# A change to a kernel

A Trainium2 kernel in Tile. Each change is traced through the code before it is run; then its result is given, and at the end why.

## The inputs

From the reference program:

~~~python
D_MODEL = 1024
BATCH = 1
SEQ = 256
DEPTH = 2
DEC_BATCH = 8
DEC_SEQ = 1
PAST_LEN = 1024
PAGE_SIZE = 128
N_A_LAYERS = DEPTH // 2
N_B_LAYERS = DEPTH - N_A_LAYERS
SSM_GROUP = 16
N_SSM_GROUPS = D_MODEL // SSM_GROUP
SSM_STATE = 64
DT_MIN = 1e-3
DT_MAX = 1e-1
DIL_WINDOWS = (128, 512, 2048)
DIL_RATES = (1, 4, 16)
N_DIL = 3
HEADS_PER_GROUP = 8
HEAD_DIM = 64
ATTN_WIDTH = HEADS_PER_GROUP * HEAD_DIM
D_FF = 2816
EPS = 1e-6
NEG = -1e30
kernel_name = 'yoco_s5_dilated_alibi_macaron'
~~~

The reference program's inputs, by name, type and shape:

~~~text
x_prompt: float32 [1, 256, 1024]
x_sample: float32 [8, 1, 1024]
state_ssm_re: float32 [1, 8, 64, 64]
state_ssm_im: float32 [1, 8, 64, 64]
cache_kv_w128: float32 [8, 128, 2, 8, 64]
cache_kv_w512: float32 [8, 512, 2, 8, 64]
cache_kv_w2048: float32 [8, 1024, 2, 8, 64]
norm_ffn1: float32 [2, 1024]
ffn1_w_in: float32 [2, 1024, 5632]
ffn1_w_out: float32 [2, 2816, 1024]
norm_mix: float32 [2, 1024]
norm_ffn2: float32 [2, 1024]
ffn2_w_in: float32 [2, 1024, 5632]
ffn2_w_out: float32 [2, 2816, 1024]
norm_kv: float32 [1024]
norm_final: float32 [1024]
ssm_log_dt: float32 [1, 64]
ssm_lambda_re: float32 [1, 64, 64]
ssm_lambda_im: float32 [1, 64, 64]
ssm_b_re: float32 [1, 64, 64, 16]
ssm_b_im: float32 [1, 64, 64, 16]
ssm_c_re: float32 [1, 64, 16, 64]
ssm_c_im: float32 [1, 64, 16, 64]
ssm_d: float32 [1, 64, 16]
glu_w: float32 [1, 1024, 2048]
glu_b: float32 [1, 2048]
attn_w_q: float32 [1, 1024, 1536]
attn_w_kv: float32 [1024, 3072]
attn_w_o: float32 [1, 512, 1024]
~~~

## The kernel

This version passes the check below. Parts that the changes do not touch are left out, as marked.

~~~python
import math
import numpy as np
import concourse.bass as bass
from concourse import mybir
F32 = mybir.dt.float32
F32R = mybir.dt.float32r
I32 = mybir.dt.int32
AF = mybir.ActivationFunctionType
ALU = mybir.AluOpType
AX = mybir.AxisListType
PSUM = bass.MemoryType.PSUM
P = 128
KC = 8
NPR = 256
NS = 8
N = NPR + NS
HC = 22
GP = 32
EPS = 1e-6
DIL = (1, 4, 16)
NCACHE = (128, 128, 64)
NKEY = (129, 129, 65)
THIRDS = ((0, 8), (8, 15), (15, 22))
KVQ = (('k', 0), ('q', 0), ('k', 1), ('q', 1), ('q', 2), ('k', 2), ('k', 3), ('q', 3), ('v', 0), ('v', 1), ('v', 2), ('v', 3))
PARTS = ((5.5, 'scores', 0, 1), (5.5, 'sample_q', 0), (6, 'scores', 0, 0), (6.5, 'probs', 0, 0), (7.5, 'norms', 0, 0),
         (8, 'probs', 0, 1), (8, 'sample_scores', 0, 1), (8, 'sample_scores', 0, 0), (8.5, 'turn', 0, 0, 0),
         (9, 'turn', 0, 0, 2), (9, 'load_k', 1), (10, 'norms', 0, 1), (10.5, 'turn', 0, 1, 0), (10.5, 'turn', 0, 0, 1),
         (11.5, 'scores', 1, 0), (12, 'probs', 1, 0), (12, 'turn', 0, 1, 2), (12.5, 'norms', 1, 0), (13, 'turn', 0, 1, 1),
         (13.5, 'scores', 1, 1), (13.5, 'probs', 1, 1), (13.5, 'sample_q', 1), (14, 'sample_scores', 1, 0),
         (14, 'sample_scores', 1, 1), (14, 'load_k', 2), (15, 'norms', 1, 1), (15.5, 'turn', 1, 1, 0),
         (15.5, 'turn', 1, 1, 1), (15.5, 'turn', 1, 0, 0), (16.5, 'turn', 1, 0, 2), (17.5, 'turn', 1, 1, 2),
         (18, 'scores', 2, 1), (18.5, 'probs', 2, 1), (18.5, 'sample_q', 2), (19, 'turn', 1, 0, 1), (19.5, 'scores', 2, 0),
         (20, 'sample_scores', 2, 1), (20, 'norms', 2, 1), (20, 'sample_scores', 2, 0), (20.5, 'load_k', 3),
         (21, 'probs', 2, 0), (23, 'norms', 2, 0), (24, 'turn', 2, 0, 0), (24, 'turn', 2, 0, 1), (24, 'sample_q', 3),
         (24.5, 'turn', 2, 0, 2), (24.5, 'scores', 3, 0), (25, 'sample_scores', 3, 1), (25, 'probs', 3, 0),
         (25, 'sample_scores', 3, 0), (25, 'turn', 2, 1, 0), (26, 'turn', 2, 1, 1), (26, 'turn', 2, 1, 2),
         (26, 'scores', 3, 1), (26, 'probs', 3, 1), (26, 'tokens', 0, 0), (26.5, 'tokens', 0, 1), (27, 'norms', 3, 0),
         (27.5, 'tokens', 0, 2), (27.5, 'sample_probs'), (28, 'sample_norms'), (28, 'values', 0), (28.5, 'tokens', 1, 0),
         (28.5, 'turn', 3, 0, 0), (28.5, 'sample_turn', 0), (28.5, 'turn', 3, 0, 2), (29, 'sample_new'),
         (29.5, 'sample_turn', 1), (29.5, 'sample_values', 0), (30, 'tokens', 1, 1), (30, 'load_v', 1, 1),
         (30.5, 'tokens', 1, 2), (31, 'norms', 3, 1), (31.5, 'turn', 3, 1, 0), (31.5, 'high'), (31.5, 'turn', 3, 0, 1),
         (32, 'turn', 3, 1, 1), (32, 'tokens', 2, 0), (32.5, 'values', 1), (33, 'sample_values', 1), (33, 'tokens', 2, 2),
         (33.5, 'tokens', 2, 1), (33.5, 'high'), (34, 'high'), (34.5, 'sample_out', 0, 1, 2), (34.5, 'tokens', 3, 0),
         (35, 'values', 2), (36, 'high'), (36.5, 'tokens', 3, 1), (37, 'turn', 3, 1, 2), (37.5, 'sample_out', 3),
         (37.5, 'tokens', 3, 2), (38, 'values', 3))
WO = 3
POOL_LOWS = (2, 3, 5, 6, 7, 8, 9, 12, 14, 17, 22, 23, 25, 28, 29, 30, 31, 33, 36, 37, 39, 40, 42)
PARAM_STEPS = 12
WARM0 = 12
NBLK = 4 * (2 * HC * KC + HC * KC) + 16 * KC + 12 * KC + 24 * KC + 8 * 4
def weight_plan():
    plan = []
    def ffn(which, layer):
        for a, b in THIRDS:
            for i in range(a, b):
                for c in (i, HC + i):
                    plan.append((which + "_w_in", layer, [(k, c) for k in range(KC)]))
            for o in range(KC):
                plan.append((which + "_w_out", layer, [(k, o) for k in range(a, b)]))
    ffn("ffn1", 0)
    for k in range(0, KC, 2):
        plan.append(("glu_w", 0, [(k + i, c) for i in range(2) for c in (0, 8, 1, 9)]))
    for o in range(2, KC):
        for c in (o, 8 + o):
            plan.append(("glu_w", 0, [(k, c) for k in range(KC)]))
    ffn("ffn2", 0)
    ffn("ffn1", 1)
    for kind, j in KVQ:
        for g in range(3):
            c = 4 * g + j if kind == "q" else 8 * g + (4 if kind == "v" else 0) + j
            plan.append(("attn_w_q" if kind == "q" else "attn_w_kv", 0, [(k, c) for k in range(KC)]))
    for o in range(0, KC, 2):
# ... lines 73 to 75 left out
class Program:
    def __init__(self, tc, I, O):
        self.tc, self.nc, self.I, self.O = tc, tc.nc, I, O
# ... lines 79 to 92 left out
    def name(self, s):
        self.uid += 1
        return f"{s}_{self.uid}"
    def T(self, pool, shape, tag, dt=F32, bufs=1):
        return pool.tile(list(shape), dt, tag=tag, name=self.name(tag), bufs=bufs)
    def bank(self, tag):
        return self.ps.tile([P, 512], F32, tag=tag, bufs=self.psb[tag], name=self.name(tag))
    def ts(self, out, a, s1, op0, s2=None, op1=None, eng=None):
        e = eng or self.nc.vector
        if op1 is None:
            e.tensor_scalar(out=out, in0=a, scalar1=s1, scalar2=None, op0=op0)
        else:
            e.tensor_scalar(out=out, in0=a, scalar1=s1, scalar2=s2, op0=op0, op1=op1)
    def stt(self, out, a, s, b, op0, op1):
        self.nc.vector.scalar_tensor_tensor(out=out, in0=a, scalar=s, in1=b, op0=op0, op1=op1)
    def tt(self, out, a, b, op, eng=None):
        (eng or self.nc.vector).tensor_tensor(out=out, in0=a, in1=b, op=op)
    def mul(self, out, a, b, eng=None):
        self.tt(out, a, b, ALU.mult, eng)
    def add(self, out, a, b, eng=None):
        self.tt(out, a, b, ALU.add, eng)
    def sub(self, out, a, b, eng=None):
        self.tt(out, a, b, ALU.subtract, eng)
    def load(self):
        n = len(self.raws)
        if n == len(self.plan):
            return
        m = len(self.plan[n][2])
        raw = self.T(self.wp, [P, 1024], "wraw", bufs=3)
        src = self.I["w"][self.woff * P * P:(self.woff + m) * P * P]
        self.nc.sync.dma_start(raw[:, :m * P], src.rearrange("(p f) -> p f", p=P))
        self.woff += m
        self.raws.append(raw)
    def high(self):
        n = len(self.conv)
        if n == len(self.plan):
            return
        m = len(self.plan[n][2]) * P
        if self.plan[n][0] == "attn_w_o":
            x = self.T(self.kv, [P, 2, 1024], "vc", F32R, bufs=4)
# ... lines 133 to 139 left out
    def low(self, n=None):
        while self.todo and (n is None or n > 0):
            self.sub(*self.todo.pop(0), eng=self.nc.gpsimd if self.lows in self.pool_lows else None)
            self.load()
            self.lows += 1
            n = None if n is None else n - 1
    def slab(self, name, layer, blocks, ahead=0):
        n = self.used
        assert self.plan[n] == (name, layer, blocks), (self.plan[n], name, layer, blocks)
        self.used += 1
        self.low(n + 1 - self.lows - ahead)
        return self.conv[n]
    def mm3(self, out, blk, act, first, last):
        nc = self.nc
        wh, wl = blk
        ah, al = act
        nc.tensor.matmul(out, wh, ah, start=first, stop=False)
        nc.tensor.matmul(out, wh, al, start=False, stop=False)
        nc.tensor.matmul(out, wl, ah, start=False, stop=last)
    def block(self, name, layer, c, acts, k0=0, tag="mm"):
        w = self.slab(name, layer, [(k0 + k, c) for k in range(len(acts))])
        pt = self.bank(tag)
        for k, a in enumerate(acts):
            self.mm3(pt[:, :N], w[k], a, k == 0, k == len(acts) - 1)
        self.high()
        return pt
    def pair(self, specs, acts, tag="mm", between=None, at=0):
        n = len(acts)
        mm = self.nc.tensor.matmul
        ws = [self.slab(name, layer, [(k0 + k, c) for k in range(n)], i) for i, (name, layer, c, k0) in enumerate(specs)]
        pts = [self.bank(tag)[:, :N] for _ in specs]
        for pt, w in zip(pts, ws):
            for k in range(n - 1):
                mm(pt, w[k][0], acts[k][0], start=(k == 0), stop=False)
                mm(pt, w[k][0], acts[k][1], start=False, stop=False)
        for pt, w in zip(pts, ws):
            for k in range(n - 1):
                mm(pt, w[k][1], acts[k][0], start=False, stop=False)
                if between is not None and pt is pts[at // 8] and k == at % 8:
                    between()
            self.mm3(pt, w[n - 1], acts[n - 1], False, True)
            self.high()
        return pts
    def flush(self):
        for fn in self.due:
            fn()
        self.due = []
    def split(self, pool, tag, src, scale=None, mid=None):
# ... lines 188 to 195 left out
        else:
            nc.scalar.activation(hi, src, AF.Copy, scale=scale)
            self.due.append(lambda: self.stt(lo, src, scale, hi.bitcast(F32), ALU.mult, ALU.subtract))
        return hi, lo
    def square(self, c, tag="sq"):
        nc = self.nc
        if c == 0:
            self.ss = [self.T(self.wk, [P, N], "ss")]
            nc.scalar.activation(self.ss[0], self.h[0], AF.Square)
            return
        sq = self.T(self.wk, [P, N], tag, bufs=1 if tag == "sq" else 2)
        if c == KC - 1:
            self.mul(sq, self.h[c], self.h[c])
            self.ss.append(sq)
        else:
            nc.scalar.activation(sq, self.h[c], AF.Square)
            self.add(self.ss[0], self.ss[0], sq, nc.gpsimd)
    def rsqrt(self, r, v, n, mid=None):
        m = n // 2
        cut = (slice(0, m), slice(m, n))
        a = self.T(self.wk, [P, n], "t1", bufs=2)
        b = self.T(self.wk, [P, n], "t2", bufs=2)
        def both(fn):
            for c in cut:
                fn(r[:, c], v[:, c], a[:, c], b[:, c])
        both(lambda r, v, a, b: self.ts(r.bitcast(I32), v.bitcast(I32), -0.5, ALU.mult, float(0x5F3759DF), ALU.add))
        both(lambda r, v, a, b: self.mul(a, r, r))
        both(lambda r, v, a, b: self.mul(a, a, v))
        both(lambda r, v, a, b: self.stt(b, a, -10.0 / 3.0, a, ALU.add, ALU.mult))
        if mid is not None:
            mid()
        both(lambda r, v, a, b: self.stt(r, b, 5.0, r, ALU.add, ALU.mult))
        both(lambda r, v, a, b: self.mul(a, r, r))
        both(lambda r, v, a, b: self.stt(a, a, -0.5 * 0.375 ** 3, v, ALU.mult, ALU.mult))
        both(lambda r, v, a, b: self.stt(r, a, 1.5 * 0.375, r, ALU.add, ALU.mult))
    def stat(self):
        pt = self.bank("aux")
        n = len(self.ss)
        for i, x in enumerate(self.ss):
            w = self.ones if x.dtype == F32R else self.ones.bitcast(F32)
            self.nc.tensor.matmul(pt[:, :N], w, x, start=(i == 0), stop=(i == n - 1))
        return pt
    def total(self):
        ss, sq = self.ss
        self.stt(ss, ss, KC * EPS, sq, ALU.add, ALU.add)
        self.ss = [ss]
    def parts(self):
        ss, sq = self.ss
        hi = self.T(self.wk, [P, N], "t1", F32R, bufs=2)
        lo = self.T(self.wk, [P, N], "t2", F32R, bufs=2)
        self.stt(hi, ss, KC * EPS, sq, ALU.add, ALU.add)
        self.total()
        self.sub(lo, ss, hi.bitcast(F32))
        self.ss = [hi, lo]
    def norm(self, tag="r", pool=None, pt=None, mid=None):
        if pt is None:
            pt = self.stat()
        r = self.T(pool or self.wk, [P, N], tag)
        self.rsqrt(r, pt[:, :N], N, mid)
        return r
    def hg(self, c, which, tag="hg"):
        g = self.gains[:, which, c:c + 1]
        return self.split(self.act, f"{tag}{c}", self.h[c], g)
# ... lines 259 to 315 left out
    def build(self):
        tc, nc, I = self.tc, self.nc, self.I
        self.psb = {"mm": 4, "aux": 4}
        with (
            tc.tile_pool(name="const", bufs=1) as self.cp,
            tc.tile_pool(name="weights", bufs=1) as self.wp,
            tc.tile_pool(name="acts", bufs=1) as self.act,
            tc.tile_pool(name="work", bufs=1) as self.wk,
            tc.tile_pool(name="ps", bufs=1, space=PSUM) as self.ps,
            tc.manual_schedule(),
        ):
            nc.scalar.preload_act_table(AF.Silu)
            self.gains = self.cp.tile([P, 8, KC], F32, name="gains")
            self.hx = [self.act.tile([P, KC // 2, N], F32, name=f"h{k}") for k in range(2)]
            self.h = [self.hx[c // 4][:, c % 4] for c in range(KC)]
            def load_x(c):
                nc.sync.dma_start(self.hx[c // 4][:, c % 4:c % 4 + 2], I["x"][:, c:c + 2])
            self.ones = self.cp.tile([P, P], F32R, name="ones")
# ... lines 334 to 336 left out
            self.ident = self.cp.tile([P, P], F32, name="ident")
            with tc.tile_pool(name="s5", bufs=1) as self.s5:
                self.prm = self.s5.tile([P, 3, GP], F32, name="prm")
# ... lines 340 to 358 left out
                def square(c):
                    nc.scalar.activation(sq[c], self.h[c], AF.Square)
                def add(a, b):
                    self.add(sq[a], sq[a], sq[b])
# ... lines 363 to 384 left out
                def post(o):
                    self.square(o)
                    if o in (2, 3):
                        self.s5_up(o - 2)
# ... lines 389 to 393 left out
            with tc.tile_pool(name="kvp", bufs=1) as self.kv:
                def post(o):
                    self.square(o)
                    nxt.append(self.hg(o, 3))
                def fill():
                    for _ in range(4):
                        yield
                    for o in range(KC):
                        yield
                        kvt.append(self.split(self.kv, f"hkv{o}", self.h[o], self.gains[:, 4, o:o + 1]))
                        yield
                        self.flush()
                    while True:
                        yield
                        self.fetch(1)
                def norm(**k):
                    self.rkv = self.norm("rkv", self.kv, **k)
                    return self.rkv
                self.ffn("ffn2", 0, hg, post, self.norm)
                hg, nxt2 = nxt, []
                def post(o):
                    self.square(o)
                    nxt2.append(self.hg(o, 5))
# ... lines 417 to 419 left out
            def post(o):
                self.square(o)
                if o == 0:
                    self.ts(self.ss[0], self.ss[0], KC * EPS, ALU.add, eng=nc.gpsimd)
                nc.scalar.activation(self.h[o], self.h[o], AF.Copy, scale=self.gains[:, 7, o:o + 1])
# ... lines 425 to 431 left out
    def s5_load(self):
        nc, I, s5 = self.nc, self.I, self.s5
        self.G = [s5.tile([P, GP, 4, 32], F32, name=f"G{j}") for j in range(2)]
        self.Tm = s5.tile([P, GP, 4, 32], F32, name="Tm")
        self.glub = s5.tile([P, 16], F32, name="glub")
        nc.sync.dma_start(self.glub, I["glub"])
        self.s0 = s5.tile([P, 2, GP, NS], F32, name="s0")
        nc.sync.dma_start(self.s0, I["s0"])
        self.fins = s5.tile([P, 2, GP, NS], F32, name="fins")
        self.inj = [s5.tile([P, GP, P], F32, name=f"inj{j}") for j in range(2)]
        self.rot = [s5.tile([P, GP, 64], F32, name=f"rot{j}") for j in range(2)]
        self.fin = s5.tile([P, 2, GP], F32, name="fin")
        self.ap = [s5.tile([P, GP, 5], F32, name=f"ap{j}") for j in range(2)]
        self.mag4 = s5.tile([P, GP], F32, name="mag4")
        self.ur = [None] * KC
    def fma(self, out, a, s, b, op0, op1, eng):
        self.ts(out, a, s, op0, eng=eng)
        self.tt(out, out, b, op1, eng)
# ... lines 450 to 459 left out
        self.ts(c, c, 1.0, ALU.add, eng=e)
        self.ts(a.bitcast(I32), b, 127.0, ALU.add, 8388608.0, ALU.mult, e)
        self.mul(out, c, a, e)
    def wrap(self, y, x, shift, add, tmp, e):
        C1, C2, C3 = 6.28125, 1.93500518798828125e-3, 3.01991598195675e-7
        k, z = tmp
        self.ts(k, x, 1.0 / (2 * math.pi), ALU.mult, shift, ALU.add, e)
        self.ts(k, k, 12582912.0, ALU.add, eng=e)
        self.ts(k, k, -12582912.0, ALU.add, eng=e)
        self.fma(y, k, -C1, x, ALU.mult, ALU.add, e)
        self.fma(z, k, -C2, y, ALU.mult, ALU.add, e)
        self.fma(y, k, -C3, z, ALU.mult, ALU.add, e)
        if add:
            self.ts(y, y, add, ALU.add, eng=e)
        self.ts(y, y, -3.1415925, ALU.max, 3.1415925, ALU.min, e)
    def cmul(self, o, a, b, t, eng=None):
        self.mul(t[0], a[0], b[0], eng)
        self.mul(t[1], a[1], b[1], eng)
        self.sub(o[0], t[0], t[1], eng)
        self.mul(t[0], a[0], b[1], eng)
        self.mul(t[1], a[1], b[0], eng)
        self.add(o[1], t[0], t[1], eng)
    def s5_build(self):
        nc, I, s5 = self.nc, self.I, self.s5
        pg = nc.gpsimd
        sm = lambda n: s5.tile([P, GP], F32, name=self.name(n))
# ... lines 486 to 525 left out
        self.ccs = s5.tile([P, 2, GP], F32, name="ccs")
# ... lines 527 to 531 left out
        nap = s5.tile([P, GP, 5], F32, name="nap")
        self.ts(nap, ap[1], -1.0, ALU.mult, eng=pg)
        src = {}
        def fetch(c, *names):
            for n in names if c < KC else ():
                src[n] = self.T(s5, {"br": [P, 2, 4, 4, 16], "bc": [P, 4, 4, 16]}[n], n)
                nc.sync.dma_start(src[n], I[n][c])
        self.ts(self.glub, self.glub, 0.5, ALU.mult, eng=pg)
        fetch(0, "br", "bc")
        for _ in range(PARAM_STEPS):
# ... lines 542 to 581 left out
        dd = s5.tile([P, KC, 32], F32, name="dd")
# ... lines 583 to 646 left out
        def spread(c):
            m = matrices(c) if c < KC else iter(())
            g = lags(c - 1) if c else iter(())
            for n in range(5):
                next(m, None)
                next(g, None)
                if n == 4:
                    next(rots, None)
                yield
        for c in range(KC + 1):
            yield from spread(c)
        for _ in rots:
# ... lines 659 to 662 left out
    def s5_up(self, c):
        nc = self.nc
        h, g = self.h[c], self.gains[:, 1, c:c + 1]
        up = self.upk[c % 4]
        e = (lambda out, x: nc.scalar.activation(out, x, AF.Copy, scale=g)) if c > 3 else (
            lambda out, x: self.ts(out, x, g, ALU.mult))
        e(up[:, :, 8:72], h[:, :NPR].rearrange("p (m s) -> p s m", s=4))
        e(up[:, 0, 0:8], h[:, NPR:])
        e(up[:, 3, 72:80], h[:, NPR:])
    def s5_sel(self, c, tag):
        nc, up = self.nc, self.upk[c % 4]
        pt = self.selb[c] = self.bank(tag)
        for j in range(4):
            for s in range(4):
                nc.tensor.matmul(pt[32 * s:32 * s + 32, j * 80:j * 80 + 80], self.ident[:, 32 * j:32 * j + 32],
                                 up[:, s], start=True, stop=True, tile_position=(0, 32 * s))
    def s5_scale(self, c, rr):
        u = self.ur[c] = self.T(self.act, [P, 4, 80], f"hg{c}h")
        self.mul(u, self.selb.pop(c)[:, :320].rearrange("p (a b) -> p a b", b=80),
                 rr[:, None, :].to_broadcast([P, 4, 80]))
    def s5_mixer(self):
# ... lines 684 to 687 left out
        for c in range(2):
            self.s5_sel(c, "mm")
        pt = self.bank("aux")
        for s in range(4):
            for c0, cols in ((8, lambda z: z[:, :NPR].rearrange("p (m s) -> p s m", s=4)[:, s]),
                             (0, lambda z: z[:, NPR:]), (72, lambda z: z[:, NPR:])):
                n = 64 if c0 == 8 else 8
                out = pt[32 * s:32 * s + 32, c0:c0 + n]
                nc.tensor.matmul(out, self.ones.bitcast(F32)[:, 0:32], cols(self.ss[0]), start=True, stop=True,
                                 tile_position=(0, 32 * s))
        for c in range(2, 6):
            self.s5_up(c)
        for c in (2, 3, 4, 5):
            self.s5_sel(c, "mm" if c < 4 else "aux")
        self.s5_up(6)
        self.s5_up(7)
        rr = s5.tile([P, 80], F32, name="rr")
        self.rsqrt(rr, pt[:, :80], 80)
        NB = 2
# ... lines 707 to 712 left out
        def stage_v(c):
            u = self.ur[c]
            st[c] = v = [self.bank("mm" if c in (1, 3) else "aux") for _ in range(2)]
            for o in range(2):
                for j in range(4):
                    nc.tensor.matmul(v[o][:, j * 72:j * 72 + 72], self.inj[o][:, 4 * c + j], u[:, j, 8:80],
                                     start=True, stop=True)
        def stage_m(c):
            v = [z[:, :288].rearrange("p (a b) -> p a b", b=72) for z in st.pop(c)]
            gs = slice(4 * c, 4 * c + 4)
            C, S = rot[0][:, gs], rot[1][:, gs]
            tmp = [self.T(wk, [P, 4, 64], tag, bufs=1 + (tag[0] == "t")) for tag in ("t1", "t2", "t1", ("r", "ss")[c % 2])]
            self.mul(tmp[0], v[0][:, :, 0:64], C)
            self.mul(tmp[3], v[0][:, :, 0:64], S)
            self.mul(tmp[2], v[1][:, :, 0:64], C)
            self.mul(tmp[1], v[1][:, :, 0:64], S)
            e = pg if c else nc.vector
            self.add(tmp[0], tmp[0], tmp[1], e)
            self.sub(tmp[2], tmp[2], tmp[3], e)
# ... lines 732 to 735 left out
        def stage_x(c):
            tmp = st.pop(c)
            z = self.T(s5, [P, 2, 4, 64], "A")
            for o in range(2):
                nc.vector.tensor_tensor_scan(
                    out=z[:, o].rearrange("p a b -> p (a b)"), data0=dec.rearrange("p a b -> p (a b)"),
                    data1=tmp[2 * o].rearrange("p a b -> p (a b)"), initial=0.0, op0=ALU.mult, op1=ALU.add)
            gs = slice(4 * c, 4 * c + 4)
            C, S = rot[0][:, gs], rot[1][:, gs]
            if c < 2:
# ... lines 746 to 751 left out
            for o in range(2):
                nc.scalar.copy(x[o][:, :, 0:8], self.s0[:, o, gs])
            self.mul(xr, z[:, 0], C)
            self.mul(xi, z[:, 0], S, pg)
# ... lines 756 to 762 left out
        def stage_y(c):
            x, u = st.pop(c), self.ur[c]
            yp = self.bank("aux")
            for s in range(4):
                c0 = 0 if s == 0 else 8
                for k in range(3):
                    for j in range(4):
# ... lines 770 to 772 left out
                        else:
                            w, a = self.G[k - 1][:, g, s], x[k - 1][:, j, c0:72]
                        nc.tensor.matmul(yp[32 * j:32 * j + 32, s * 72 + c0:s * 72 + 72], w, a,
                                         start=(k == 0), stop=(k == 2), tile_position=(0, 32 * j))
            y = self.T(wk, [P, N], "sq")
# ... lines 778 to 781 left out
        def stage_g(c, i):
            if i == 0:
                if c == 0:
                    glu.extend(self.bank("mm") for _ in range(2 * NB))
                if c % 2 == 0:
                    self.gw = self.slab("glu_w", 0, cols(c))
            w = self.gw[4 * (c % 2):4 * (c % 2) + 4]
            self.mm3(glu[i][:, :N], w[i], acc[c], c == 0, c == KC - 1)
            if i == 2 * NB - 1 and c % 2:
                self.high()
        def gate(o, pv, pz):
            t1 = self.T(wk, [P, N], "t1", bufs=2)
            t2 = self.T(wk, [P, N], "t2", bufs=2)
            nc.scalar.activation(t2, pz[:, :N], AF.Tanh, bias=self.glub[:, 8 + o:9 + o], scale=0.5)
            nc.scalar.activation(t1, pv[:, :N], AF.Identity, bias=self.glub[:, o:o + 1], scale=0.5)
            return t1, t2
        def out(o, t1, t2):
            self.stt(t1, t2, 1.0, t1, ALU.add, ALU.mult)
            self.add(self.h[o], self.h[o], t1)
            self.square(o)
            hg.append(self.hg(o, 2))
            if o < KC - 1:
                self.low()
            self.flush()
# ... lines 806 to 843 left out
                    stage_g(0, i)
        nc.sync.dma_start(self.O["sp"], self.fin)
        nc.sync.dma_start(self.O["ss"], self.fins)
        specs = lambda o: [("glu_w", 0, o), ("glu_w", 0, 8 + o)]
        w7 = self.gw
        w = self.slab("glu_w", 0, [(k, 2) for k in range(KC)])
        p2 = [self.bank("aux")]
        for k in range(KC - 1):
            self.mm3(p2[0][:, :N], w[k], acc[k], k == 0, False)
        for i in range(2 * NB):
            self.mm3(glu[i][:, :N], w7[4 + i], acc[7], False, True)
        t0 = gate(0, glu[0], glu[1])
        self.high()
        self.mm3(p2[0][:, :N], w[7], acc[7], False, True)
        t1 = gate(1, glu[2], glu[3])
        self.high()
        out(0, *t0)
        p2.append(self.block(*specs(2)[1], acc, tag="aux"))
        out(1, *t1)
        out(2, *gate(2, *p2))
        for o in range(3, KC):
            ps = [self.block(*s, acc) for s in specs(o)]
            self.low(1)
            out(o, *gate(o, *ps))
        return hg
    def attn_load(self):
        nc, I, kv = self.nc, self.I, self.kv
        self.bias = kv.tile([P, 1152], F32, name="bias")
        nc.sync.dma_start(self.bias, I["bias"])
        self.sbias = kv.tile([P, 323], F32, name="sbias")
        nc.sync.dma_start(self.sbias, I["sbias"])
        self.dmask = kv.tile([P, 8, 64], F32, name="dmask")
        nc.sync.dma_start(self.dmask, I["dmask"])
        self.sel = kv.tile([P, 4], F32, name="sel")
        nc.sync.dma_start(self.sel, I["sel"])
        self.SS = [kv.tile([P, 323], F32, name=f"SS{q}") for q in range(2)]
        self.vs = kv.tile([P, 4, 3, NS], F32, name="vs")
        self.pn = kv.tile([P, 4, 3, NS], F32, name="pn")
        self.pr = kv.tile([P, 2, 3, 4], F32, name="pr")
        self.kc = {}
        self.vc = {}
        self.loads = []
        self.load_k(0)
        self.v2 = None
        for q in range(2):
            for i in range(3):
                if q == 0 or i != 1:
                    self.load_v(q, i)
    def fetch(self, n):
        for _ in range(min(n, len(self.loads))):
            self.loads.pop(0)()
    def load_k(self, j):
        def load(q, g):
            t = self.T(self.kv, [P, 4, NKEY[g]], f"kc{g}", bufs=2)
            self.nc.sync.dma_start(t, self.I[f"kc{g}"][j, q])
            self.kc[j, q, g] = t
        for q in range(2):
            for g in range(3):
                self.loads.append(lambda q=q, g=g: load(q, g))
    def load_v(self, q, i):
        def load(b):
            if b == 0:
                if i < 2 or q == 0:
                    v = self.T(self.kv, [P, 4, 512], "vc", bufs=4)
                    if i == 2:
                        self.v2 = v
                self.vc[q, i] = self.v2[64 * q:64 * q + 64] if i == 2 else v
            self.nc.sync.dma_start(self.vc[q, i][:, b:b + 2], self.I[f"vc{i}"][:, 4 * q + b:4 * q + b + 2])
        for b in (0, 2):
            self.loads.append(lambda b=b: load(b))
    def kvq(self, kind, g, j, acts, t, mid):
        nc, kv = self.nc, self.kv
        if kind == "q":
            pt = self.block("attn_w_q", 0, 4 * g + j, acts)
            x = self.T(self.act, [P, N], f"hid{4 + g}{'hl'[j % 2]}")
            self.stt(x, pt[:, :N], 0.125, self.rq, ALU.mult, ALU.mult)
            t[kind, g] = x
            mid()
# ... lines 922 to 935 left out
        self.low()
    def tokens(self, j, g, t):
        nc = self.nc
        x = t["v", g]
        vt = self.T(self.kv, [P, 2, P], f"vt{g}", bufs=2)
        z = self.bank("aux")
        for k in range(2):
            nc.tensor.transpose(z[:, k * P:(k + 1) * P], x[:, k * P:(k + 1) * P], self.ident)
        nc.scalar.copy(vt, z[:, :256].rearrange("p (a b) -> p a b", b=P))
        t["vt", g] = vt
    def sample_q(self, j, t):
        nc, kv = self.nc, self.kv
        qb = t["qb"] = self.T(kv, [P, 3, NS, 32], "qb")
        nc.gpsimd.memset(qb, 0.0)
        for g in range(3):
            for k in range(2):
                ps_ = slice(64 * k, 64 * k + 64)
                nc.gpsimd.tensor_copy(qb[ps_, g, :, 2 * j + k], t["q", g][ps_, NPR:])
            for q in range(2):
                nc.gpsimd.tensor_copy(self.kc[j, q, g][:, :, 128 if g == 0 else 0],
                                      t["k", g][:, NPR + 4 * q:NPR + 4 * q + 4])
    def sample_scores(self, j, q, t):
        nc = self.nc
        pt = self.bank("aux")
        for g, c0 in enumerate((0, 194, 129)):
            kc = self.kc.pop((j, q, g))
            for b in range(4):
                nc.tensor.matmul(pt[32 * b:32 * b + 32, c0:c0 + NKEY[g]], t["qb"][:, g, 4 * q + b], kc[:, b],
                                 start=True, stop=True, tile_position=(0, 32 * b))
        self.add(self.SS[q], self.sbias if j == 0 else self.SS[q], pt[:, :323])
    def exps(self, *ss):
        nc, kv = self.nc, self.kv
        ms = [self.T(kv, [P, 1], "m", bufs=4) for _ in ss]
        ls = [self.T(kv, [P, 1], "l", bufs=4) for _ in ss]
        for s, m, l in zip(ss, ms, ls):
            nc.vector.tensor_reduce(out=m, in_=s, axis=AX.X, op=ALU.max, negate=True)
            nc.scalar.activation(s, s, AF.Exp, bias=m, accum_out=l)
        return ls
    def scale(self, ss, ls):
        for s, l in zip(ss, ls):
            self.nc.vector.reciprocal(l, l)
            self.nc.scalar.activation(s, s, AF.Copy, scale=l)
    def scores(self, j, k, t):
        nc, kv = self.nc, self.kv
        ps_ = slice(64 * k, 64 * k + 64)
        sl = 2.0 ** (-(2 * j + k) / 3.0)
        b0, b1, b2 = (self.bank("aux") for _ in range(3))
        dst = ((b0, 0), (b0, 256), (b1, 0))
        for g in range(3):
            kt, qt = t["k", g], t["q", g]
            z, o = dst[g]
            nc.tensor.matmul(z[:, o:o + 256], qt[ps_, 128:256], kt[ps_, 0:256], start=True, stop=True)
            nc.tensor.matmul(b2[:, g * P:(g + 1) * P], qt[ps_, 0:128], kt[ps_, 0:128], start=True, stop=True)
        s1 = self.T(kv, [P, 768], "S1", bufs=2)
        s0 = self.T(kv, [P, 384], "S0", bufs=2)
        self.stt(s1[:, 0:512], self.bias[:, 0:512], sl, b0[:, :512], ALU.mult, ALU.add)
        self.stt(s1[:, 512:768], self.bias[:, 512:768], sl, b1[:, :256], ALU.mult, ALU.add)
        self.stt(s0, self.bias[:, 768:1152], sl, b2[:, :384], ALU.mult, ALU.add)
        t["p", k] = s1, s0
    def probs(self, j, k, t):
        t["l", k] = self.exps(*t["p", k])
    def norms(self, j, k, t):
        self.scale(t["p", k], t["l", k])
    def turn(self, j, k, g, t):
        nc = self.nc
        s1, s0 = t["p", k]
        if j == 2:
            if k == 0:
                t["b", g] = self.T(self.act, [P, 2, P], f"hg{6 + g // 2}{'hl'[g % 2]}")
            pt = self.T(self.act, [P, 2 * P], f"hg{2 * k + g // 2}{'hl'[g % 2]}"), t["b", g][:, k]
        else:
            if g == 0:
                t["pt", k] = self.T(self.kv, [P, 3, 384], "PT", bufs=4)
            pt = t["pt", k][:, g, 0:256], t["pt", k][:, g, 256:384]
        z = self.bank("aux")
        nc.tensor.transpose(z[:, 0:128], s0[:, g * P:(g + 1) * P], self.ident)
        for kk in range(2):
            nc.tensor.transpose(z[:, 128 + kk * P:256 + kk * P],
                                s1[:, g * 256 + kk * P:g * 256 + (kk + 1) * P], self.ident)
        copy = nc.vector.tensor_copy if g == 1 else nc.scalar.copy
        if j == 2:
            for x, c in zip(pt, (slice(0, 256), slice(256, 384))):
                copy(x, z[:, c])
        else:
            copy(t["pt", k][:, g], z[:, :384])
        t["pt", k, g] = pt
    def values(self, j, t):
        nc = self.nc
        z = self.bank("aux")
        for g in range(3):
            for kk in range(2):
                for k in range(2):
                    nc.tensor.matmul(z[64 * k:64 * k + 64, kk * P:256], t["vt", g][:, kk, 64 * k:64 * k + 64],
                                     t["pt", k, g][kk],
                                     start=(g == 0 and kk == 0), stop=(g == 2 and kk == 1),
                                     tile_position=(0, 64 * k))
        hi, lo = self.mg[j]
        nc.scalar.copy(hi[:, :NPR], z[:, :NPR])
        self.sub(lo[:, :NPR], z[:, :NPR], hi.bitcast(F32)[:, :NPR])
    TILES = ((0, 128), (195, 128), (130, 64))
    NEW = (128, 194, 129)
    def sample_probs(self):
        self.sl = self.exps(*self.SS)
    def sample_norms(self):
        self.scale(self.SS, self.sl)
    def sample_turn(self, q):
        nc = self.nc
        z = self.bank("aux")
        ps_ = slice(64 * q, 64 * q + 64)
        for i, (c0, n) in enumerate(self.TILES):
            if i == 2:
                c0, n = c0 - 64 * q, n + 64 * q
            nc.tensor.transpose(z[:n, i * P:(i + 1) * P], self.SS[q][:, c0:c0 + n], self.ident)
        pT = self.T(self.kv, [P, 384], "spT", bufs=2)
        nc.scalar.copy(pT[:, 0:256], z[:, 0:256])
        nc.scalar.copy(pT[ps_, 256:384], z[ps_, 256:384])
        self.spT[q] = pT
    def sample_new(self):
        nc = self.nc
        for q in range(2):
            for g, c in enumerate(self.NEW):
                self.ts(self.pr[:, q, g], self.sel, self.SS[q][:, c:c + 1], ALU.mult)
        z = self.bank("aux")
        zv = z[:, :96].rearrange("p (j q x) -> p j q x", j=4, q=2)
        for j in range(4):
            nc.tensor.matmul(z[:, 24 * j:24 * j + 24], self.dmask[:, 2 * j:2 * j + 2].rearrange("p a b -> p (a b)"),
                             self.pr.rearrange("p q g b -> p (q g b)"), start=True, stop=True)
        for q in range(2):
            nc.scalar.copy(self.pn[:, :, :, 4 * q:4 * q + 4], zv[:, :, q].rearrange("p j (g b) -> p j g b", g=3))
    def sample_values(self, q):
        nc, kv = self.nc, self.kv
        o = self.bank("aux")
        for i, (c0, n) in enumerate(self.TILES):
            r0 = 64 * q if i == 2 else 0
            for b in range(4):
                nc.tensor.matmul(o[32 * b:32 * b + 32, :],
                                 self.spT[q][r0:r0 + n, i * P + 32 * b:i * P + 32 * b + 32], self.vc[q, i][:, b],
                                 start=(i == 0), stop=(i == 2), tile_position=(r0, 32 * b))
        om = self.om[q] = self.T(kv, [P, 4, NKEY[0]], "kc0", bufs=2).rearrange(
            "p a b -> p (a b)")[:, :512].rearrange("p (a b) -> p a b", b=64)
        self.mul(om, o.rearrange("p (a b) -> p a b", b=64), self.dmask)
    def sample_out(self, *js):
        nc, kv = self.nc, self.kv
        if js[0] == 0:
            z = self.bank("aux")
            zv = z[:, :32].rearrange("p (j b) -> p j b", b=NS)
            for q in range(2):
                for j in range(4):
                    nc.tensor.matmul(zv[:, j, 4 * q:4 * q + 4],
                                     self.om[q][:, 2 * j:2 * j + 2].rearrange("p a b -> p (a b)"),
                                     self.sel, start=True, stop=True)
            self.mo = self.T(kv, [P, 4, NS], "mo")
            nc.scalar.copy(self.mo, zv)
        a = slice(js[0], js[-1] + 1)
        self.mul(self.pn[:, a], self.pn[:, a], self.vs[:, a])
        for g in range(3):
# ... lines 1092 to 1096 left out
    def attention(self, hq, hkv):
# ... lines 1098 to 1102 left out
        t = [{} for _ in range(4)]
        parts = list(PARTS)
        def due(n):
            while parts and parts[0][0] <= n:
                part, *a = parts.pop(0)[1:]
                if part in ("scores", "probs", "norms", "turn", "tokens", "values", "sample_q", "sample_scores"):
                    a.append(t[a[0]])
                getattr(self, part)(*a)
# ... lines 1111 to 1121 left out
        for o in range(WO):
            if o % 2 == 0:
                w = self.slab("attn_w_o", 0, [(k, o + i) for i in range(2) for k in range(4)])
                ws += [w[0:4], w[4:8]]
            pts.append(self.bank("mm" if o < 4 else "aux"))
            for k in range(3):
                self.mm3(pts[o][:, :N], ws[o][k], self.mg[k], k == 0, False)
            due(37 + o)
        for o in range(KC):
            if o < WO:
                pt = pts[o]
                self.mm3(pt[:, :N], ws[o][3], self.mg[3], False, True)
            else:
                if o % 2 == 0:
                    w = self.slab("attn_w_o", 0, [(k, o + i) for i in range(2) for k in range(4)])
                pt = self.bank("mm")
                for k in range(4):
                    self.mm3(pt[:, :N], w[4 * (o % 2) + k], self.mg[k], k == 0, k == 3)
            self.add(self.h[o], self.h[o], pt[:, :N])
            self.flush()
            hg.append(self.hg(o, 6))
            self.square(o, ("sq", "t1", "t2")[o % 3])
            if o == KC - 1:
                self.flush()
            self.low()
        return hg
def _tables():
    neg = -1e30
    i = np.arange(256)
    bias = np.zeros((P, 1152), np.float64)
    full = np.zeros((3, 256, 256))
    for g in range(3):
        slope = 2.0 ** (-8.0 * (8 * g + 1) / 24.0)
        diff = i[:, None] - i[None, :]
        ok = (diff >= 0) & (diff % DIL[g] == 0) & (diff <= (128, 512, 2048)[g])
        full[g] = np.where(ok, -slope * diff, neg)
        bias[:, g * 256:(g + 1) * 256] = full[g][128:]
        bias[:, 768 + g * 128:768 + (g + 1) * 128] = full[g][:128, :128]
    sb = np.zeros((4, 32, 323))
    for h in range(8):
        sl = [2.0 ** (-8.0 * (8 * g + h + 1) / 24.0) for g in range(3)]
        sb[:, h, 0:128] = -sl[0] * (128 - np.arange(128))
        sb[:, h, 130:194] = -sl[2] * 16 * (64 - np.arange(64))
        sb[:, h, 195:323] = -sl[1] * 4 * (128 - np.arange(128))
    dm = np.zeros((4, 32, 8))
    dm[:, np.arange(8), np.arange(8)] = 1.0
    sel = np.zeros((4, 32, 4))
    for b in range(4):
        sel[b, :, b] = 1.0
    f = lambda a: np.ascontiguousarray(a.astype(np.float32))
    return {"bias": f(bias), "sbias": f(sb.reshape(P, 323)), "dmask": f(np.repeat(dm.reshape(P, 8, 1), 64, 2)),
            "sel": f(sel.reshape(P, 4)), "ident": np.eye(P, dtype=np.float32)}
def _pair(a):
    a = a.reshape((GP, 2, 64) + a.shape[2:])
    a = np.moveaxis(a, 0, 2)
    return a.reshape((P, GP) + a.shape[3:])
def _arrays(v):
    A = dict(_tables())
    x = np.concatenate([v["x_prompt"][0], v["x_sample"][:, 0]], 0)
    A["x"] = x.T.reshape(KC, P, N).transpose(1, 0, 2)
    g = [v["norm_ffn1"][0], v["norm_mix"][0], v["norm_ffn2"][0], v["norm_ffn1"][1], v["norm_kv"],
         v["norm_mix"][1], v["norm_ffn2"][1], v["norm_final"]]
    A["gains"] = np.stack(g).reshape(8, KC, P).transpose(2, 0, 1)
    ldt = np.broadcast_to(v["ssm_log_dt"][0][:, None], (64, 64))
    A["ssm"] = np.stack([_pair(v["ssm_lambda_re"][0]), _pair(v["ssm_lambda_im"][0]), _pair(ldt)], 1)
    A["glub"] = v["glu_b"][0].reshape(16, P).T
    A["s0"] = np.stack([_pair(v[f"state_ssm_{z}"][0].transpose(1, 2, 0)) for z in ("re", "im")], 1)
    bc = [_pair(v["ssm_b_re"][0]), _pair(v["ssm_b_im"][0]),
          _pair(v["ssm_c_re"][0].transpose(0, 2, 1)), _pair(v["ssm_c_im"][0].transpose(0, 2, 1))]
    A["bc"] = np.stack(bc, 1).reshape(P, 4, KC, 4, 16).transpose(2, 0, 1, 3, 4)
    br = np.stack(bc[:2], 0).reshape(2, 4, 32, KC, 4, 16).transpose(3, 2, 0, 1, 4, 5)
    A["br"] = np.tile(br, (1, 4, 1, 1, 1, 1))
    dd = np.zeros((4, 32, KC, 32), np.float32)
    d = v["ssm_d"][0].reshape(KC, 4, 32)
    dd[:, np.arange(32), :, np.arange(32)] = d.transpose(2, 1, 0)
    A["dd"] = dd.reshape(P, KC, 32)
    caches = [v["cache_kv_w128"], v["cache_kv_w512"][:, ::4], v["cache_kv_w2048"][:, ::16]]
    for n, c in enumerate(caches):
        n_k = c.shape[1]
        k = c[:, :, 0].reshape(2, 4, n_k, 4, P)
        kc = np.zeros((4, 2, P, 4, n_k + 1), np.float32)
        o = 0 if n == 0 else 1
        kc[..., o:o + n_k] = k.transpose(3, 0, 4, 1, 2)
# ... lines 1205 to 1207 left out
_OUT = {"y": (P, KC, N), "kv": (24, P, N), "sp": (P, 2, GP), "ss": (P, 2, GP, NS)}
def kernel(**inputs):
# ... lines 1210 to 1215 left out
    I = {k: nc.dram_tensor(f"in_{k}", a.shape, mybir.dt.from_np(a.dtype), kind="ExternalInput").ap()
         for k, a in arrays.items()}
    I["w"] = nc.dram_tensor("in_w", (NBLK * P * P,), F32, kind="ExternalInput").ap()
    O = {k: nc.dram_tensor(f"out_{k}", s, F32, kind="ExternalOutput").ap() for k, s in _OUT.items()}
# ... lines 1220 to 1225 left out
    for name, layer, blocks in prog.plan:
        m = v[name] if name == "attn_w_kv" else v[name][layer]
        n = len(blocks)
        dst = w[off:off + n * P * P].reshape(P, n, P)
        for i, (k, c) in enumerate(blocks):
            dst[:, i] = m[k * P:(k + 1) * P, c * P:(c + 1) * P]
        off += n * P * P
    arrays["w"] = w
    r = run_bass_kernel_spmd(nc, [{f"in_{k}": a for k, a in arrays.items()}], core_ids=[0]).results[0]
    y = r["out_y"].transpose(2, 1, 0).reshape(N, KC * P)
    kv = r["out_kv"].reshape(3, 2, 4 * P, N).transpose(0, 3, 1, 2).reshape(3, N, 2, 8, 64)
    def unpair(a):
        a = a.reshape((2, 64, GP) + a.shape[2:])
        return np.moveaxis(a, 2, 0).reshape((64, 64) + a.shape[3:])
    sp = [unpair(r["out_sp"][:, k])[None, None] for k in range(2)]
    ss = [unpair(r["out_ss"][:, k]).transpose(2, 0, 1)[None] for k in range(2)]
    c = np.ascontiguousarray
    return (c(y[None, :NPR]), c(y[NPR:, None]), c(sp[0]), c(sp[1]),
            c(kv[0][None, 128:NPR]), c(kv[1][None, :NPR]), c(kv[2][None, :NPR]),
            c(ss[0]), c(ss[1]),
            c(kv[0][NPR:, None]), c(kv[1][NPR:, None]), c(kv[2][NPR:, None]))
~~~

## The check

Each version is built for the chip and then run in the instruction-level simulator with its race detector on. The run must end, and the outputs must be finite and agree with the reference within bounds. A version can fail by a data race, a semaphore race, a deadlock, NaN or inf, wrong values, a read of memory that it has not written, or a refusal by the build. The simulator fills memory that was never written with NaN and refuses most reads of bytes that still belong to an earlier tile. Tile gives a tile its slot at its first write; tiles of one tag take their slots in the order in which the code first writes them, while other ready work may be reordered; a deadlock over slots is found when the kernel is built.

## Change 1, to the kernel above

~~~diff
--- before.py
+++ after.py
@@ -22,27 +22,30 @@
 NKEY = (129, 129, 65)
 THIRDS = ((0, 8), (8, 15), (15, 22))
 KVQ = (('k', 0), ('q', 0), ('k', 1), ('q', 1), ('q', 2), ('k', 2), ('k', 3), ('q', 3), ('v', 0), ('v', 1), ('v', 2), ('v', 3))
-PARTS = ((5.5, 'scores', 0, 1), (5.5, 'sample_q', 0), (6, 'scores', 0, 0), (6.5, 'probs', 0, 0), (7.5, 'norms', 0, 0),
-         (8, 'probs', 0, 1), (8, 'sample_scores', 0, 1), (8, 'sample_scores', 0, 0), (8.5, 'turn', 0, 0, 0),
-         (9, 'turn', 0, 0, 2), (9, 'load_k', 1), (10, 'norms', 0, 1), (10.5, 'turn', 0, 1, 0), (10.5, 'turn', 0, 0, 1),
-         (11.5, 'scores', 1, 0), (12, 'probs', 1, 0), (12, 'turn', 0, 1, 2), (12.5, 'norms', 1, 0), (13, 'turn', 0, 1, 1),
-         (13.5, 'scores', 1, 1), (13.5, 'probs', 1, 1), (13.5, 'sample_q', 1), (14, 'sample_scores', 1, 0),
-         (14, 'sample_scores', 1, 1), (14, 'load_k', 2), (15, 'norms', 1, 1), (15.5, 'turn', 1, 1, 0),
-         (15.5, 'turn', 1, 1, 1), (15.5, 'turn', 1, 0, 0), (16.5, 'turn', 1, 0, 2), (17.5, 'turn', 1, 1, 2),
-         (18, 'scores', 2, 1), (18.5, 'probs', 2, 1), (18.5, 'sample_q', 2), (19, 'turn', 1, 0, 1), (19.5, 'scores', 2, 0),
-         (20, 'sample_scores', 2, 1), (20, 'norms', 2, 1), (20, 'sample_scores', 2, 0), (20.5, 'load_k', 3),
-         (21, 'probs', 2, 0), (23, 'norms', 2, 0), (24, 'turn', 2, 0, 0), (24, 'turn', 2, 0, 1), (24, 'sample_q', 3),
-         (24.5, 'turn', 2, 0, 2), (24.5, 'scores', 3, 0), (25, 'sample_scores', 3, 1), (25, 'probs', 3, 0),
-         (25, 'sample_scores', 3, 0), (25, 'turn', 2, 1, 0), (26, 'turn', 2, 1, 1), (26, 'turn', 2, 1, 2),
-         (26, 'scores', 3, 1), (26, 'probs', 3, 1), (26, 'tokens', 0, 0), (26.5, 'tokens', 0, 1), (27, 'norms', 3, 0),
-         (27.5, 'tokens', 0, 2), (27.5, 'sample_probs'), (28, 'sample_norms'), (28, 'values', 0), (28.5, 'tokens', 1, 0),
-         (28.5, 'turn', 3, 0, 0), (28.5, 'sample_turn', 0), (28.5, 'turn', 3, 0, 2), (29, 'sample_new'),
+PARTS = ((5.5, 'sample_q', 0), (5.5, 'scores', 0, 0), (6, 'scores', 0, 1), (6.5, 'scores', 0, 2),
+         (7, 'probs', 0, 0), (7.5, 'probs', 0, 1), (8, 'norms', 0, 0), (8, 'sample_scores', 0, 1),
+         (8, 'sample_scores', 0, 0), (8.5, 'turn', 0, 0, 0), (9, 'turn', 0, 0, 2), (9, 'load_k', 1),
+         (9, 'norms', 0, 1), (9.5, 'turn', 0, 0, 1), (10, 'turn', 0, 1, 0), (10.5, 'turn', 0, 1, 1),
+         (11, 'turn', 0, 1, 2), (11.5, 'scores', 1, 0), (12, 'scores', 1, 1), (12.5, 'scores', 1, 2),
+         (13, 'probs', 1, 0), (13.5, 'probs', 1, 1), (13.5, 'sample_q', 1), (14, 'sample_scores', 1, 0),
+         (14, 'sample_scores', 1, 1), (14, 'load_k', 2), (14, 'norms', 1, 0), (14.5, 'turn', 1, 0, 0),
+         (15, 'turn', 1, 0, 2), (15, 'norms', 1, 1), (15.5, 'turn', 1, 0, 1), (16, 'turn', 1, 1, 0),
+         (16.5, 'turn', 1, 1, 1), (17, 'turn', 1, 1, 2), (17.5, 'scores', 2, 0), (18, 'scores', 2, 1),
+         (18.5, 'scores', 2, 2), (18.5, 'sample_q', 2), (19, 'probs', 2, 0), (19.5, 'probs', 2, 1),
+         (20, 'sample_scores', 2, 1), (20, 'norms', 2, 0), (20, 'sample_scores', 2, 0), (20.5, 'load_k', 3),
+         (21, 'norms', 2, 1), (24, 'turn', 2, 0, 0), (24, 'sample_q', 3), (24.5, 'turn', 2, 0, 1),
+         (24.5, 'turn', 2, 0, 2), (25, 'sample_scores', 3, 1), (25, 'sample_scores', 3, 0), (25, 'turn', 2, 1, 0),
+         (25.5, 'turn', 2, 1, 1), (25.5, 'turn', 2, 1, 2), (26, 'scores', 3, 0), (26, 'tokens', 0, 0),
+         (26.5, 'scores', 3, 1), (26.5, 'tokens', 0, 1), (27, 'scores', 3, 2), (27, 'probs', 3, 0),
+         (27.5, 'tokens', 0, 2), (27.5, 'probs', 3, 1), (27.5, 'sample_probs'), (28, 'norms', 3, 0),
+         (28, 'sample_norms'), (28, 'values', 0), (28.5, 'tokens', 1, 0), (28.5, 'turn', 3, 0, 0),
+         (28.5, 'sample_turn', 0), (28.5, 'norms', 3, 1), (28.5, 'turn', 3, 0, 2), (29, 'sample_new'),
          (29.5, 'sample_turn', 1), (29.5, 'sample_values', 0), (30, 'tokens', 1, 1), (30, 'load_v', 1, 1),
-         (30.5, 'tokens', 1, 2), (31, 'norms', 3, 1), (31.5, 'turn', 3, 1, 0), (31.5, 'high'), (31.5, 'turn', 3, 0, 1),
-         (32, 'turn', 3, 1, 1), (32, 'tokens', 2, 0), (32.5, 'values', 1), (33, 'sample_values', 1), (33, 'tokens', 2, 2),
-         (33.5, 'tokens', 2, 1), (33.5, 'high'), (34, 'high'), (34.5, 'sample_out', 0, 1, 2), (34.5, 'tokens', 3, 0),
-         (35, 'values', 2), (36, 'high'), (36.5, 'tokens', 3, 1), (37, 'turn', 3, 1, 2), (37.5, 'sample_out', 3),
-         (37.5, 'tokens', 3, 2), (38, 'values', 3))
+         (30.5, 'tokens', 1, 2), (31, 'turn', 3, 0, 1), (31.5, 'turn', 3, 1, 0), (31.5, 'high'),
+         (32, 'turn', 3, 1, 1), (32, 'tokens', 2, 0), (32.5, 'values', 1), (33, 'sample_values', 1),
+         (33, 'tokens', 2, 2), (33.5, 'tokens', 2, 1), (33.5, 'high'), (34, 'high'), (34.5, 'sample_out', 0, 1, 2),
+         (34.5, 'tokens', 3, 0), (35, 'turn', 3, 1, 2), (35, 'values', 2), (36, 'high'), (36.5, 'tokens', 3, 1),
+         (37.5, 'sample_out', 3), (37.5, 'tokens', 3, 2), (38, 'values', 3))
 WO = 3
 POOL_LOWS = (2, 3, 5, 6, 7, 8, 9, 12, 14, 17, 22, 23, 25, 28, 29, 30, 31, 33, 36, 37, 39, 40, 42)
 PARAM_STEPS = 12
@@ -868,7 +871,7 @@
         return hg
     def attn_load(self):
         nc, I, kv = self.nc, self.I, self.kv
-        self.bias = kv.tile([P, 1152], F32, name="bias")
+        self.bias = kv.tile([P, 3, 384], F32, name="bias")
         nc.sync.dma_start(self.bias, I["bias"])
         self.sbias = kv.tile([P, 323], F32, name="sbias")
         nc.sync.dma_start(self.sbias, I["sbias"])
@@ -968,31 +971,29 @@
         ms = [self.T(kv, [P, 1], "m", bufs=4) for _ in ss]
         ls = [self.T(kv, [P, 1], "l", bufs=4) for _ in ss]
         for s, m, l in zip(ss, ms, ls):
-            nc.vector.tensor_reduce(out=m, in_=s, axis=AX.X, op=ALU.max, negate=True)
+            nc.vector.tensor_reduce(out=m, in_=s, axis=AX.XY if len(s.shape) == 3 else AX.X, op=ALU.max, negate=True)
             nc.scalar.activation(s, s, AF.Exp, bias=m, accum_out=l)
         return ls
     def scale(self, ss, ls):
         for s, l in zip(ss, ls):
             self.nc.vector.reciprocal(l, l)
             self.nc.scalar.activation(s, s, AF.Copy, scale=l)
-    def scores(self, j, k, t):
+    def scores(self, j, g, t):
         nc, kv = self.nc, self.kv
-        ps_ = slice(64 * k, 64 * k + 64)
-        sl = 2.0 ** (-(2 * j + k) / 3.0)
-        b0, b1, b2 = (self.bank("aux") for _ in range(3))
-        dst = ((b0, 0), (b0, 256), (b1, 0))
-        for g in range(3):
-            kt, qt = t["k", g], t["q", g]
-            z, o = dst[g]
-            nc.tensor.matmul(z[:, o:o + 256], qt[ps_, 128:256], kt[ps_, 0:256], start=True, stop=True)
-            nc.tensor.matmul(b2[:, g * P:(g + 1) * P], qt[ps_, 0:128], kt[ps_, 0:128], start=True, stop=True)
-        s1 = self.T(kv, [P, 768], "S1", bufs=2)
-        s0 = self.T(kv, [P, 384], "S0", bufs=2)
-        self.stt(s1[:, 0:512], self.bias[:, 0:512], sl, b0[:, :512], ALU.mult, ALU.add)
-        self.stt(s1[:, 512:768], self.bias[:, 512:768], sl, b1[:, :256], ALU.mult, ALU.add)
-        self.stt(s0, self.bias[:, 768:1152], sl, b2[:, :384], ALU.mult, ALU.add)
-        t["p", k] = s1, s0
+        if g == 0:
+            t["p"] = [self.T(kv, [P, 3, 384], "S", bufs=2) for _ in range(2)]
+        kt, qt = t["k", g], t["q", g]
+        zs = [self.bank("aux") for _ in range(2)]
+        for c, q, n in ((0, slice(128, 256), 256), (256, slice(0, 128), 128)):
+            for k, z in enumerate(zs):
+                ps_ = slice(64 * k, 64 * k + 64)
+                nc.tensor.matmul(z[:, c:c + n], qt[ps_, q], kt[ps_, 0:n], start=True, stop=True)
+        for k, z in enumerate(zs):
+            sl = 2.0 ** (-(2 * j + k) / 3.0)
+            self.stt(t["p"][k][:, g], self.bias[:, g], sl, z[:, :384], ALU.mult, ALU.add)
     def probs(self, j, k, t):
+        s = t["p"][k]
+        t["p", k] = s[:, :, 0:256], s[:, :, 256:384]
         t["l", k] = self.exps(*t["p", k])
     def norms(self, j, k, t):
         self.scale(t["p", k], t["l", k])
@@ -1008,10 +1009,9 @@
                 t["pt", k] = self.T(self.kv, [P, 3, 384], "PT", bufs=4)
             pt = t["pt", k][:, g, 0:256], t["pt", k][:, g, 256:384]
         z = self.bank("aux")
-        nc.tensor.transpose(z[:, 0:128], s0[:, g * P:(g + 1) * P], self.ident)
+        nc.tensor.transpose(z[:, 0:128], s0[:, g], self.ident)
         for kk in range(2):
-            nc.tensor.transpose(z[:, 128 + kk * P:256 + kk * P],
-                                s1[:, g * 256 + kk * P:g * 256 + (kk + 1) * P], self.ident)
+            nc.tensor.transpose(z[:, 128 + kk * P:256 + kk * P], s1[:, g, kk * P:(kk + 1) * P], self.ident)
         copy = nc.vector.tensor_copy if g == 1 else nc.scalar.copy
         if j == 2:
             for x, c in zip(pt, (slice(0, 256), slice(256, 384))):
@@ -1148,15 +1148,15 @@
 def _tables():
     neg = -1e30
     i = np.arange(256)
-    bias = np.zeros((P, 1152), np.float64)
+    bias = np.zeros((P, 3, 384), np.float64)
     full = np.zeros((3, 256, 256))
     for g in range(3):
         slope = 2.0 ** (-8.0 * (8 * g + 1) / 24.0)
         diff = i[:, None] - i[None, :]
         ok = (diff >= 0) & (diff % DIL[g] == 0) & (diff <= (128, 512, 2048)[g])
         full[g] = np.where(ok, -slope * diff, neg)
-        bias[:, g * 256:(g + 1) * 256] = full[g][128:]
-        bias[:, 768 + g * 128:768 + (g + 1) * 128] = full[g][:128, :128]
+        bias[:, g, :256] = full[g][128:]
+        bias[:, g, 256:] = full[g][:128, :128]
     sb = np.zeros((4, 32, 323))
     for h in range(8):
         sl = [2.0 ** (-8.0 * (8 * g + h + 1) / 24.0) for g in range(3)]
~~~

### Trace

1. The hunks, in order.
 - `PARTS`: a new order and new times. `scores` is now indexed (j, g), and its second index runs 0..2. `probs`, `norms` and `turn` keep (j, k) but move. The tags affected include `S`, `l`, `m`, `PT`, the `hg*` tags of `turn`, and the `aux` banks.
 - `attn_load`: the `bias` tile becomes [P, 3, 384].
 - `exps`: the reduce takes `AX.XY` when the operand has three dims.
 - `scores`: tag `S` (bufs 2) replaces `S1` and `S0`. Two `aux` banks are used per call, with one evacuation per head.
 - `probs`: slices `t["p"][k]` into `t["p", k]`.
 - `turn`: 3-D indexing of `s0` and `s1`.
 - `_tables`: `bias` is stored as [P, 3, 384].

2. Table and tile: does each bias block still meet its scores? `bias[:, g, :256] = full[g][128:]` holds queries 128..255, and `bias[:, g, 256:]` holds queries 0..127 against keys 0..127. In `scores`, columns 0..255 come from `qt[ps_, 128:256]` with 256 keys, and columns 256..383 from `qt[ps_, 0:128]` with 128 keys. The blocks match. The DMA has 1152 elements per partition on both sides. Space: old `S1` plus `S0` was (3072 + 1536) * 2 = 9216 bytes, and `S` is 4608 * 2 = 9216 bytes. There is no growth.

3. Banks in `scores`. Each call takes two `aux` tiles of 512 fp32, one for each k, and uses 384 columns. The heads sit on rows 0..63 and 64..127, which are different row tiles. The Trainium skill says two row tiles must not write one PSUM bank at the same time, and here `z` differs per k. Within one bank the two matmuls fill disjoint columns 0..255 and 256..383, each alone with `start=True`. The second clears written-bits only, not data, so the first result stays. The `scalar_tensor_tensor` has one PSUM input and one SBUF input, which is legal for VectorE.

4. Names. `t["p"]` is a list created at g == 0. `t["p", 0]` has a tuple key, so there is no clash. For j = 0 the order is `scores` 0, 1, 2 at 5.5, 6, 6.5, then `probs` at 7 and 7.5. For j = 3 it is 26, 26.5, 27, then `probs` 3,0 at 27 and later in the tuple. All three g columns of `S` are therefore written before the reduce. `s[:, :, 0:256]` is [P, 3, 256]; `XY` reduces it to [P, 1]. `AF.Exp` with `accum_out` sums over both free dims. In `turn`, `s0[:, g]` is [P, 128] and `s1[:, g, kk*P:(kk+1)*P]` is [P, 128], as the transposes need.

5. Slots of `S`: two tiles for one j fill both slots. It is enough that the next j's `scores` g = 0 follows all six turns. For j = 1 it is 11.5 against the last turn (0,1,2) at 11. For j = 2 it is 17.5 against (1,1,2) at 17. For j = 3 it is 26 against (2,1,2) at 25.5. In each case the last readers are emitted first, so this closes.

6. Operands of `scores`. KVQ gives units k0 0..2, q0 3..5, k1 6..8, q1 9..11, q2 12..14, k2 15..17, k3 18..20, q3 21..23. `scores` 2,0 at 17.5 needs k2 g 0, unit 15. `scores` 2,2 is at 18.5, after unit 17. The q tag `hid{4+g}` alternates on j % 2, so q2 from unit 12 reuses q0, last read at 6.5; q3 from unit 21 reuses q1, last read at 13.5. The tags of k and v in `kvq` are in left-out lines, and no verdict rests on them.

7. `PT` (bufs 4) and the `hg*` tags. Every (j, k) meets g == 0 first: for example 8.5, 10, 14.5, 16, 28.5 and 31.5. j = 0 and j = 1 fill four slots; (3,0,0) at 28.5 comes after `values` 0 at 28, which releases two. For j = 2 the turns start at 24, after the last q unit 23, so the `hg` operands are no longer needed by projections. `t["b", g]` is made at k == 0 for every g before k == 1.

8. Tags `m` and `l`: `ls = [self.T(kv, [P, 1], "l", bufs=4) for _ in ss]` takes two slots per `exps` call. They remain live until `scale`, which does `reciprocal(l, l)` and then an activation with `scale=l`. How many pairs are open at once?
 - j = 0: `probs` 7 and 7.5 open four, `norms` 8 and 9 close them.
 - j = 1: 13 and 13.5 open four, 14 and 15 close them.
 - j = 2: 19 and 19.5, then 20 and 21.
 - j = 3: `probs` 3,0 at 27 and `probs` 3,1 at 27.5 open four. The next entry is `(27.5, 'sample_probs')`, which calls `self.exps(*self.SS)` and first writes a fifth and a sixth `l`. Only then comes `(28, 'norms', 3, 0)`, the first release.
 In the old list `norms` 3,0 stood at 27, before `sample_probs` at 27.5, so four were open at most. The `m` tiles end inside `exps` and do not add up.

9. Does something let the fifth `l` through? Its first write is the Exp activation for `SS[0]` on ScalarE. A slot frees only when the `l` of `probs` 3,0 has been read by the ScalarE Copy in `norms` 3,0, emitted later on the same engine. The Trainium skill gives ScalarE a strict FIFO queue. So with the written order, the Exp waits for a slot that the Copy behind it must free: a cycle. Only a reordering that lifts that Copy ahead could break it. The body is under `tc.manual_schedule()`, whose name points to the written order being kept, and the old list placed each tight release ahead of its next claim (turn (1,0,1) at 19 before `scores` 2,0 at 19.5). The times cannot swap the entries, because `due` pops `parts` from the front.

10. Weighing. Layout, banks, names and the `S` and `PT` slots close. The `l` tag needs six live tiles in four slots at 27.5, with the release emitted afterwards on the same queue. The forecast is a slot deadlock, found at the build; the remaining doubt is whether the scheduler would move `norms` 3,0 ahead.

Verdict before the run: it deadlocks (chance of passing: 8 in 100).

### Result

The version deadlocked.

~~~text
DeadlockException: Deadlock detected!
Tile l_1832_11355 (needed by I-11358, InstActivation from kernel.py::975) is waiting for a slot of tag 'l' of pool 'kvp' (bufs=4); all of that tag's slots are held by l_1818_11302, l_1819_11303, l_1828_11347, l_1829_11348.
If the tiles on a line above must be live at the same time, raise bufs= for their tag or give some of them another tag.
  line 1220, in kernel: with tile.TileContext(nc) as tc:
~~~

## Trying a fix

Step 8 found this fault: l_1818_11302 and l_1819_11303 belong to `probs` 3,0, l_1828_11347 and l_1829_11348 to `probs` 3,1, and l_1832_11355 is the first of `sample_probs`. Placing `norms` 3,0 before `sample_probs` frees the two slots needed, without raising `bufs=4`.

~~~diff
--- before.py
+++ after.py
@@ -38,5 +38,5 @@
          (25.5, 'turn', 2, 1, 1), (25.5, 'turn', 2, 1, 2), (26, 'scores', 3, 0), (26, 'tokens', 0, 0),
          (26.5, 'scores', 3, 1), (26.5, 'tokens', 0, 1), (27, 'scores', 3, 2), (27, 'probs', 3, 0),
-         (27.5, 'tokens', 0, 2), (27.5, 'probs', 3, 1), (27.5, 'sample_probs'), (28, 'norms', 3, 0),
+         (27.5, 'tokens', 0, 2), (27.5, 'probs', 3, 1), (27.5, 'norms', 3, 0), (27.5, 'sample_probs'),
          (28, 'sample_norms'), (28, 'values', 0), (28.5, 'tokens', 1, 0), (28.5, 'turn', 3, 0, 0),
          (28.5, 'sample_turn', 0), (28.5, 'norms', 3, 1), (28.5, 'turn', 3, 0, 2), (29, 'sample_new'),
~~~

`norms` 3,0 now releases two `l` tiles before `sample_probs` claims two, so at most four are live. `probs` 3,0 at 27 still precedes `norms` 3,0, and `sample_norms` still follows `sample_probs`. No tile or byte is added. `S`, `PT` and `aux` recount cleanly. The remaining doubt is a second slot cycle or late read in the left-out `kvq` lines that the deadlock hid. Chance of passing: 89 in 100.

The patched version passed the check.

The run confirms that the swap in `PARTS` removes the slot deadlock, and no second fault showed; the patched version was not run on a chip. The patch cures the fault and gives up the change's placing of `sample_probs` ahead of `norms` 3,0. Another place to mend is `bufs=4` on the `l` line: it would have to hold the six tiles of step 8.

## Why change 1 failed

The deciding rule is that a tile needs a free slot of its tag at its first write; it comes from the stated check. Before the change the order of `PARTS` protected the same `bufs=4` line: `(27, 'norms', 3, 0)` stood ahead of `(27.5, 'sample_probs')`, so at most four `l` tiles were live.

On a chip. The build stops while the instructions are being ordered, so no program exists and nothing reaches a chip.

The trace in hindsight. The forecast before the run of change 1 was right. Steps 8 and 9 decided it, by the count of open `l` tiles and by the write that has to wait, and both hold. Step 9 read the effect of `manual_schedule` from its name, a guess; the result settles that nothing lifted `norms` 3,0 ahead. Step 6 left the k and v tags of `kvq` to unseen lines. The patched version differs from the failing one only by the order of two entries of `PARTS` and the time of one of them, so its pass supports the closures on layout, `S` and `PT`.

To carry over. When a hand-written order of steps is changed, recount for each tag whose tiles share slots how many tiles lie between first write and last use (read or write) at every point, including those of a helper shared with another path (here `exps` through `sample_probs`), and compare with `bufs`. Where the count is higher, look for the release: if it stands behind the waiting write on the same engine and nothing reorders them, the two form a cycle.
